# A change to a kernel

A Trainium2 kernel in raw Bass. Each change is traced through the code before it is run; then its result is given, and at the end why.

## The inputs

From the reference program:

~~~python
D_MODEL = 1024
BATCH = 1
SEQ = 1024
DEPTH = 1
DSA_HEADS = D_MODEL // 128
DSA_HEAD_DIM = 64
DSA_LATENT = D_MODEL // 8
IDX_HEADS = 4
IDX_DIM = 32
TOPK_MAX = 256
DIFF_HEADS = D_MODEL // 256
DIFF_QK_DIM = 64
DIFF_V_DIM = 2 * DIFF_QK_DIM
DSA_OUT = DSA_HEADS * DSA_HEAD_DIM
DIFF_OUT = DIFF_HEADS * DIFF_V_DIM
MIX_WIDTH = DSA_OUT + DIFF_OUT
IN_SPLITS = (DSA_HEADS * DSA_HEAD_DIM,
             DSA_LATENT,
             IDX_HEADS * IDX_DIM,
             IDX_DIM,
             IDX_HEADS,
             DIFF_HEADS * 2 * DIFF_QK_DIM,
             DIFF_HEADS * 2 * DIFF_QK_DIM,
             DIFF_HEADS * DIFF_V_DIM)
IN_WIDTH = sum(IN_SPLITS)
Q_BLOCK = 128
N_GROUPS = 4
EXPERTS_PER_GROUP = 8
N_EXPERTS = N_GROUPS * EXPERTS_PER_GROUP
EXPERT_TOPK = 2
D_EXPERT = D_MODEL // 4
EPS = 1e-6
kernel_name = "hybrid_dsa_diffattn_hmoe_block"
_drawn_inputs = setup_inputs
def setup_inputs(seed: int = 0) -> dict:
    key = jax.random.key(seed)
    ks = jax.random.split(key, 26)
    f32 = jnp.float32
    D = D_MODEL
    def nrm(k, shape, std):
        return jax.random.normal(k, shape, f32) * std
    def gain(k, shape):
        return 1.0 + 0.05 * jax.random.normal(k, shape, f32)
    return {
        "x": nrm(ks[0], (BATCH, SEQ, D), 1.0),
        "c": nrm(ks[1], (BATCH, D), 1.0),
        "w_ada": nrm(ks[2], (DEPTH, D, 6 * D), 0.5 * D ** -0.5),
        "b_ada": nrm(ks[3], (DEPTH, 6 * D), 0.02),
        "g_attn": gain(ks[4], (DEPTH, D)),
        "w_in": nrm(ks[5], (DEPTH, D, IN_WIDTH), D ** -0.5),
        "g_kv": gain(ks[6], (DEPTH, DSA_LATENT)),
        "w_uk": nrm(ks[7], (DEPTH, DSA_HEADS, DSA_LATENT, DSA_HEAD_DIM), DSA_LATENT ** -0.5),
        "w_uv": nrm(ks[8], (DEPTH, DSA_HEADS, DSA_LATENT, DSA_HEAD_DIM), DSA_LATENT ** -0.5),
        "lam_q1": nrm(ks[9], (DEPTH, DIFF_QK_DIM), 0.1),
        "lam_k1": nrm(ks[10], (DEPTH, DIFF_QK_DIM), 0.1),
        "lam_q2": nrm(ks[11], (DEPTH, DIFF_QK_DIM), 0.1),
        "lam_k2": nrm(ks[12], (DEPTH, DIFF_QK_DIM), 0.1),
        "g_sub": gain(ks[13], (DEPTH, DIFF_V_DIM)),
        "w_out": nrm(ks[14], (DEPTH, MIX_WIDTH, D), MIX_WIDTH ** -0.5),
        "g_moe": gain(ks[15], (DEPTH, D)),
        "w_group": nrm(ks[16], (DEPTH, D, N_GROUPS), D ** -0.5),
        "b_group": nrm(ks[17], (DEPTH, N_GROUPS), 0.01),
        "w_router": nrm(ks[18], (DEPTH, D, N_EXPERTS), D ** -0.5),
        "b_router": nrm(ks[19], (DEPTH, N_EXPERTS), 0.01),
        "w_gate": nrm(ks[20], (DEPTH, N_EXPERTS, D, D_EXPERT), D ** -0.5),
        "w_up": nrm(ks[21], (DEPTH, N_EXPERTS, D, D_EXPERT), D ** -0.5),
        "w_down": nrm(ks[22], (DEPTH, N_EXPERTS, D_EXPERT, D), D_EXPERT ** -0.5),
        "g_final": gain(ks[23], (D,)),
    }
def setup_inputs(seed=0):
    import zlib
    import numpy as np
    out = dict(_drawn_inputs(seed))
    spreads = {}
    factors = {'g_kv': 7.386,
     'lam_q1': 8.0,
     'lam_k1': 8.0,
     'lam_k2': 43.744,
     'g_sub': 5.134,
     'g_moe': 3.457,
     'b_group': 8.0,
     'b_router': 8.0,
     'lam_q2': 8.0}
    for name, (base, spread) in spreads.items():
        noise = np.random.default_rng([zlib.crc32(name.encode()), seed]).standard_normal(out[name].shape)
        drawn = base * np.exp(spread * noise) if base else spread * noise
        out[name] = __import__('jax').numpy.asarray(drawn.astype(out[name].dtype))
    for name, factor in factors.items():
        out[name] = (out[name] * factor).astype(out[name].dtype)
    return out
~~~

## The kernel

This version passes the check below. Parts that the changes do not touch are left out, as marked.

~~~python
import math
from contextlib import ExitStack
import concourse.bass as bass
from concourse import mybir
F32 = mybir.dt.float32
I32 = mybir.dt.int32
U32 = mybir.dt.uint32
BF16 = mybir.dt.bfloat16
ALU = mybir.AluOpType
ACT = mybir.ActivationFunctionType
AX_X = mybir.AxisListType.X
P = 128
BANK = 512
# ... lines 14 to 16 left out
    kind, _, t = tile_at(i)
    step = 4 if kind == "diff" else 2
# ... lines 19 to 36 left out
def hybrid_layer(nc, x, c, w_ada, b_ada, g_attn, w_in, g_kv, w_uk, w_uv, lam_q1, lam_k1, lam_q2, lam_k2,
                 g_sub, w_out, g_moe, w_group, b_group, w_router, b_router, w_gate, w_up, w_down, g_final, out):
    _, S, D = x.shape
    T = S // P
    KC = D // P
    _, NH, LAT, DH = w_uk.shape
# ... lines 43 to 45 left out
    NE = w_router.shape[2]
    EPG = NE // NG
    NR = NG + NE
# ... lines 49 to 52 left out
    OFF_FQ = OFF_LAT + LAT + IH * ID + ID + IH
    NIDX = OFF_FQ - OFF_LAT
    DIFF = (w_in.shape[2] - OFF_FQ) // 3
    NDIFF = DIFF // DV
    TOPK = min(256, S // 4)
    T0 = TOPK // P
    EPS = 1e-6
# ... lines 60 to 74 stand in the diff
    KV = NH + T
    SLABS = [8, 9, 12, 13] + list(range(8)) + [10, 11, 14, 15]
    KV_FROM = 10
    UNITS = 4
    NA = 2 * UNITS * T
    GROUPS = [0]
# ... lines 81 to 98 stand in the diff
    for t in sel_tiles:
        sc_off[t] = at
        at += P * (t + 1)
    SCW = at
    NS = len(sel_tiles)
    ONACT = 2
# ... lines 105 to 111 stand in the diff
            return ctx.enter_context(nc.sbuf_tensor(name, shape, dt))
        def sem(name):
            return ctx.enter_context(nc.semaphore(name))
        class Chain:
            def __init__(self, eng, s):
                self.eng, self.s, self.base, self.n = eng, s, 0, 0
            def __call__(self, ins):
                ins.then_inc(self.s, 1)
                self.n += 1
                self.eng.wait_ge(self.s, self.base + self.n)
# ... lines 122 to 127 left out
        HT = sb("HT", [P, KC, S])
        QKV = sb("QKV", [P, 6 * 4096])
        X = sb("X", [P, 8192])
        SC = sb("SC", [P, SCW])
        BIAS = sb("BIAS", [P, 3, S])
        R = sb("R", [P, S])
        ident = sb("ident", [P, P])
        ones = sb("ones", [P, P])
        not_before = sb("not_before", [P, P])
# ... lines 137 to 142 stand in the diff
        gcol = sb("gcol", [P, KC])
# ... lines 144 to 172 left out
        logits = sb("logits", [P, T, NR])
# ... lines 174 to 181 stand in the diff
        PS = ctx.enter_context(nc.psum_tensor("PS", [P, 8, BANK], F32))
# ... lines 183 to 191 left out
        XT = X[:, :].rearrange("p (t d) -> p t d", t=T)
        iqT = X[:, 0:S]
        ikT = X[:, S:2 * S]
# ... lines 195 to 201 stand in the diff
        vf = QKV[:, 5 * 4096:6 * 4096]
        HF = HT[:, :, :].rearrange("p k n -> p (k n)")
        sc_buf = [X[:, 2 * S * n:2 * S * (n + 1)].rearrange("p (m n) -> p m n", m=2) for n in range(4)]
        PT = [a.rearrange("p (g n) -> p g n", g=4) for a in (HF[:, 0:2048], QKV[:, 5 * 4096:5 * 4096 + 2048])]
# ... lines 206 to 230 left out
        consts, pchain = sem("consts"), sem("pchain")
# ... lines 232 to 238 left out
        ranked, place_done = sem("ranked"), sem("place_done")
# ... lines 240 to 246 left out
        xt_ps, xt_act, mod_done, aff_act, aff_dve = (
            sem(n) for n in ("xt_ps", "xt_act", "mod_done", "aff_act", "aff_dve"))
# ... lines 249 to 256 left out
        dchain, sel_done = sem("dchain"), sem("sel_done")
# ... lines 258 to 263 left out
        op_ps, x2_done, x2_sq, x2_rstd, h2_done = (
            sem(n) for n in ("op_ps", "x2_done", "x2_sq", "x2_rstd", "h2_done"))
        h2_out = [sem(f"h2_out{i}") for i in range(2)]
        h2T_ps, h2T_sb, lg_ps, lg_sb = (sem(n) for n in ("h2T_ps", "h2T_sb", "lg_ps", "lg_sb"))
        route_exp, e2_in, sel_ps, sel_in = (
            sem(n) for n in ("route_exp", "e2_in", "sel_ps", "sel_in"))
        oh_done, route_done = sem("oh_done"), sem("route_done")
        gu_in = [sem(f"gu_in{i}") for i in range(RING)]
        dn_in = [sem(f"dn_in{i}") for i in range(RING)]
        xg_in = [sem(f"xg_in{i}") for i in range(2)]
        y_out = [sem(f"y_out{i}") for i in range(2)]
        idx_done, t_ps, t_sb, gu_ps, sg_done, hid_done, ht_ps, ht_sb, dn_ps, y_sb, rows_out = (
            sem(n) for n in ("idx_done", "t_ps", "t_sb", "gu_ps", "sg_done", "hid_done", "ht_ps",
                             "ht_sb", "dn_ps", "y_sb", "rows_out"))
        yg_in = [sem(f"yg_in{i}") for i in range(T)]
# ... lines 279 to 283 left out
        WGU = [w.rearrange("p (g c n) -> p c g n", g=2, c=KC) for w in gu_at]
        WDN = [w.rearrange("p (c n) -> p c n", c=2) for w in dn_at]
        xg = [HF[:, 1024 * i:1024 * (i + 1)] for i in range(2)]
        hgT = [HF[:, 2048 + 1024 * i:3072 + 1024 * i] for i in range(2)]
        ysb = [HF[:, 4096 + 1024 * i:5120 + 1024 * i] for i in range(2)]
# ... lines 289 to 292 left out
        hidT = [HF[:, 7424 + 256 * i:7680 + 256 * i] for i in range(2)]
        gfin = BIAS[:, 2, :]
        yg = [[QKV[:, D * (2 * i + k):D * (2 * i + k + 1)] for k in range(2)] for i in range(T)]
        rbig = [HF[:, T * NE * i:T * NE * (i + 1)].rearrange("p (t e) -> p t e", t=T) for i in range(14)]
        pick = BIAS[:, 0, 0:2 * T * NE].rearrange("p (k t e) -> p k t e", k=2, t=T)
        chosen = BIAS[:, 0, 512:512 + T * NE].rearrange("p (t e) -> p t e", t=T)
# ... lines 299 to 307 stand in the diff
        wg_d = w_gate[0].rearrange("e (p c) n -> e p (c n)", c=KC)
# ... lines 309 to 312 left out
        def gate_up_load(sp, e, b):
            for dst, src in ((gu_at[b][:, 0:2048], wg_d), (gu_at[b][:, 2048:4096], wu_d)):
                sp.dma_start(dst, src[bass.ds(e, 1)].rearrange("o p n -> (o p) n")).then_inc(gu_in[b], 16)
# ... lines 316 to 322 stand in the diff
        @block.sync
        def _(sp):
            sp.dma_start(vrows[0:MODC, :], b_ada[0, 0:2 * D].rearrange("(j p) -> j p", p=P)).then_inc(vec_in, 16)
# ... lines 326 to 336 left out
            def slab_load(i):
                at = P * SLABS[i] + (OFF_FQ - NH * DH if SLABS[i] >= 4 else 0)
                if i >= 2:
                    sp.wait_ge(pj_ps, 2 * (i - 1))
                sp.dma_start(WS[:, i % 2], win_d[:, :, at:at + P]).then_inc(ws_in[i % 2], 16)
# ... lines 342 to 346 left out
            for i in range(4):
                sp.wait_ge(part_ps, i + 1)
                ada_load(4 + i)
                if i == 1:
                    sp.wait_ge(xt_ps, 2 * KC)
                    for n in range(2):
                        slab_load(n)
            for r in range(NROW):
# ... lines 355 to 360 left out
                    b_load(r + 2)
# ... lines 362 to 372 stand in the diff
            sp.dma_start(wo, w_out[0].rearrange("(k p) n -> p k n", p=P)).then_inc(wo_in, 16)
# ... lines 374 to 381 left out
            for t in range(T):
                sp.dma_start(XT[:, t, :], x_d[t]).then_inc(x_in[min(t, 1)], 16)
                if t == 0:
                    for r in range(1, 4):
                        sp.dma_start(mod_rows[r], mod_dram[:, D * r:D * (r + 1)].partition_broadcast(P).rearrange(
# ... lines 387 to 456 stand in the diff
            sp.wait_ge(fin_out, 16 * T)
        @block.gpsimd
        def _(pool):
            link = Chain(pool, pchain)
            pool.memset(ident[:, :], 0.0).then_inc(pchain, 1)
# ... lines 462 to 464 left out
            pool.affine_select(out=ident[:, :], in_=ident[:, :], compare_op=ALU.not_equal, fill=1.0, base=0,
                               pattern=[[-1, P]], channel_multiplier=1).then_inc(consts, 1)
            pool.memset(ones[:, :], 1.0).then_inc(consts, 1)
            pool.affine_select(out=not_before[:, :], in_=not_before[:, :], compare_op=ALU.is_ge, fill=-1.0, base=-1,
                               pattern=[[1, P]], channel_multiplier=-1).then_inc(consts, 1)
            pool.memset(neghalf[:, :], -0.5).then_inc(consts, 1)
# ... lines 471 to 477 stand in the diff
            pool.iota(tok[:, :], pattern=[[P, T]], base=0, channel_multiplier=1,
                      allow_small_or_imprecise_dtypes=True).then_inc(consts, 1)
            link(pool.iota(R[:, :], pattern=[[1, S]], base=P - S, channel_multiplier=-1,
                           allow_small_or_imprecise_dtypes=True))
            pool.affine_select(out=R[:, :], in_=R[:, :], compare_op=ALU.is_ge, fill=NEG, base=S - P,
                               pattern=[[-1, S]], channel_multiplier=1).then_inc(consts, 1)
# ... lines 484 to 486 left out
            for half in range(2):
                pool.wait_ge(sq_done, T // 2 * (half + 1))
                rstd(T // 2 * half, T // 2, D).then_inc(rstd_done, 1)
            pool.wait_ge(wi_in, 16)
            for k in range(4):
                pool.tensor_copy(WIK[:, :, ID * k:ID * (k + 1)], WI[:, :, LAT + IH * ID:LAT + IH * ID + ID]
# ... lines 493 to 500 stand in the diff
                pool.wait_ge(ix_acc, IH * (i + 1))
                diag = SC[:, sc_off[t] + P * t:sc_off[t] + P * (t + 1)]
                pool.affine_select(out=diag, in_=diag, compare_op=ALU.is_ge, fill=LOW, base=0,
                                   pattern=[[-1, P]], channel_multiplier=1).then_inc(ix_mask, 1)
# ... lines 505 to 515 left out
            for i, t in enumerate(sel_tiles):
                w = P * (t + 1)
                sc = SC[:, sc_off[t]:sc_off[t] + w]
                above, _, run = (a[:, 0:w] for a in sel_tmp[i % 2])
# ... lines 520 to 530 left out
            for t in range(T):
                pool.wait_ge(x2_sq, t + 1)
                rstd(2 * T + t, 1, D).then_inc(x2_rstd, 1)
            def gather(n):
# ... lines 535 to 551 stand in the diff
                                   first_tok[:, i:i + T].unsqueeze(2).to_broadcast([P, T, NT]), ALU.mult
                                   ).then_inc(tok_high, 1)
# ... lines 554 to 575 stand in the diff
                pool.wait_ge(fin_sq, T // 2 + 2 * k + 2)
                rstd(3 * T + T // 2 + 2 * k, 2, D).then_inc(fin_rstd, 1)
        @block.scalar
        def _(act):
            act.wait_ge(cols_sb, 1)
            act.activation(cexp[:, :], cols[:, MODC:MODC + KC], ACT.Exp, scale=-1.0).then_inc(cexp_done, 1)
# ... lines 582 to 731 left out
            for t in range(T):
# ... lines 733 to 737 left out
                for h in range(2):
# ... lines 739 to 741 left out
# ... lines 742 to 748 stand in the diff
            act.wait_ge(e2_in, 1)
            act.activation(rt[:, 3, :], rt[:, 3, :], ACT.Exp).then_inc(route_exp, 1)
            def ev_t(e, b):
# ... lines 752 to 754 left out
                act.activation(hgT[b], PS[:, 0:2, :].rearrange("p a n -> p (a n)"), ACT.Copy).then_inc(t_sb, 1)
# ... lines 756 to 760 left out
            def ev_h(e, b):
# ... lines 762 to 764 left out
                act.activation(hidT[b], PS[:, 4 + 3 * b, 0:DE], ACT.Copy).then_inc(ht_sb, 1)
# ... lines 766 to 768 left out
            for n in range(NSTEP):
                ev_h(n, n % 2)
                if n + 1 < NSTEP:
                    ev_sg(n + 1, (n + 1) % 2)
                if n + 2 < NSTEP:
# ... lines 774 to 783 stand in the diff
# ... lines 784 to 792 left out
        def _(dve):
# ... lines 794 to 801 left out
            dve.tensor_copy(cact32[:, :, :], cact[:, :].unsqueeze(2).to_broadcast([P, KC, 32])).then_inc(cact_done, 1)
# ... lines 803 to 978 left out
            def sub_norm(h):
# ... lines 980 to 982 left out
                for k in range(4):
                    dve.scalar_tensor_tensor(out=osb[:, P * k:P * (k + 1)], in0=PS[:, 6 + h % 2, P * k:P * (k + 1)],
# ... lines 985 to 991 stand in the diff
# ... lines 992 to 1049 left out
            for t in range(T + 1):
# ... lines 1051 to 1068 left out
                if t >= 1:
# ... lines 1070 to 1072 left out
                    if t == T:
                        dve.wait_ge(op_ps, 2 * T)
                        dve.memset(ovc[:, 10, :], 0.0).then_inc(dchain, 1)
# ... lines 1076 to 1088 left out
            dve.wait_ge(op_ps, 2 * T)
            ri, past = rbig[6], rbig[7]
# ... lines 1091 to 1105 stand in the diff
                                          key_col))
            dve.tensor_scalar(junk_e, key_e[0:NE, :], key_col, 0.0, ALU.is_gt, ALU.add, accum_out=place_col
# ... lines 1108 to 1128 stand in the diff
            link.n += 1
            link(dve.tensor_scalar(ni, ni, 7, None, ALU.arith_shift_right))
# ... lines 1131 to 1137 stand in the diff
            link(dve.scalar_tensor_tensor(out=jump, in0=ov_base, scalar=float(P), in1=jump, op0=ALU.mult,
                                          op1=ALU.subtract))
            link(dve.tensor_tensor(past, past, by_expert(jump), ALU.mult))
            link(dve.tensor_tensor(ri, ri, past, ALU.add))
            link(dve.tensor_tensor(pair, pick, ri.unsqueeze(1).to_broadcast([P, 2, T, NE]), ALU.mult))
            dve.tensor_reduce(rt[:, 7:9, :], pair, AX_X, ALU.add).then_inc(place_done, 1)
            dve.wait_ge(place_done, 1)
            link(dve.tensor_copy(slot[:, :, :], rt[:, 7:9, :]))
            dve.tensor_scalar(tile_int, slot[:, :, :], 7, None, ALU.arith_shift_right).then_inc(dchain, 1)
            dve.tensor_scalar(row_int, slot[:, :, :], P - 1, None, ALU.bitwise_and).then_inc(dchain, 1)
            link.n += 2
            dve.wait_ge(dchain, link.base + link.n)
            dve.tensor_copy(tile_of.rearrange("p (k t) -> p k t", k=2), tile_int).then_inc(dchain, 1)
            dve.tensor_copy(row_of.rearrange("p (k t) -> p k t", k=2), row_int).then_inc(dchain, 1)
            link.n += 2
            dve.wait_ge(dchain, link.base + link.n)
# ... lines 1154 to 1162 left out
            link(dve.tensor_reduce(pg, gx[:, :, :], AX_X, ALU.add))
# ... lines 1164 to 1170 stand in the diff
            link(dve.tensor_scalar(ovx[:, 0:NOV], ovx[:, 0:NOV], float(NE - 1), None, ALU.min))
            link(dve.tensor_copy(ovx[:, NOV:NOV + 1], ov_end[:, NE - 1:NE]))
            link(dve.tensor_copy(ovi[:, 0:NOV + 1], ovx[:, 0:NOV + 1]))
# ... lines 1174 to 1178 left out
            dve.sem_inc(route_done, 1)
# ... lines 1180 to 1188 left out
            def ev_y(e, b, stored):
                dve.wait_ge(dn_ps, e + 1)
                dve.wait_ge(y_out[b], stored * 16)
                dve.tensor_tensor(ysb[b], PS[:, 5:7, :].rearrange("p a n -> p (a n)"), rows[3], ALU.mult
                                  ).then_inc(y_sb, 1)
            ev_hid(0, 0)
            for n in range(NSTEP):
                if n + 1 < NSTEP:
                    ev_hid(n + 1, (n + 1) % 2)
# ... lines 1198 to 1207 stand in the diff
            for t in range(T):
                y1, y2 = yg[t]
                dve.wait_ge(yg_in[t], 32)
# ... lines 1211 to 1214 left out
            for t in range(T):
                dve.wait_ge(fin_rstd, 1 if t < T // 2 else t // 2)
                dve.scalar_tensor_tensor(out=XT[:, t, :], in0=XT[:, t, :], scalar=ss[:, 3 * T + t:3 * T + t + 1],
# ... lines 1218 to 1224 stand in the diff
            def turn_x(half):
                pe.wait_ge(xn_done, 4 * half + 4)
                for j in range(KC):
# ... lines 1228 to 1233 left out
                    end.then_inc(xt_ps, 1)
# ... lines 1235 to 1450 left out
            for t in range(T + 2):
# ... lines 1452 to 1482 left out
                if t >= 2:
# ... lines 1484 to 1486 left out
                    pe.matmul(PS[:, 7, NE * q:NE * (T + 1)], ones[:, :],
                              new.unsqueeze(1).to_broadcast([P, T + 1 - q, NE]), start=(q == 0), stop=False)
# ... lines 1489 to 1500 stand in the diff
                pe.wait_ge(oh_done, i // 4 + 1)
                end = pe.matmul(PS[:, 2, 0:2 * NT], row_is[:, i, :], tile_tok[:, i, :, :], start=(i == 0),
                                 stop=(i == 2 * T - 1))
            end.then_inc(sel_ps, 1)
            pe.wait_ge(route_done, 1)
            def turn_rows(e, b, arrived):
                pe.wait_ge(xg_in[b], arrived)
                if not isinstance(e, int) or e >= 1:
                    pe.wait_ge(t_sb, e)
                for c_ in range(KC):
# ... lines 1511 to 1528 stand in the diff
                if not isinstance(e, int) or e >= 2:
                    pe.wait_ge(ht_sb, e - 1)
                for c_ in range(2):
# ... lines 1532 to 1554 stand in the diff
            for n in range(NSTEP):
                turn_hidden(n, n % 2)
                if n + 1 < NSTEP:
                    gate_up(n + 1, (n + 1) % 2, *weights_of(n + 1))
                if n + 2 < NSTEP:
                    turn_rows(n + 2, n % 2, 16 * (n // 2 + 2))
# ... lines 1561 to 1576 stand in the diff
# ... lines 1577 to 1582 left out
    for name in _INS:
        a = _np.ascontiguousarray(inputs[name])
        arrays[f"in_{name}_dram"] = a
        args.append(nc.dram_tensor(f"in_{name}_dram", a.shape, _mybir.dt.from_np(a.dtype), kind="ExternalInput").ap())
    shape = inputs["x"].shape
    args.append(nc.dram_tensor("out_0_dram", shape, _mybir.dt.float32, kind="ExternalOutput").ap())
# ... lines 1589 to 1591 left out
~~~

## The check

Each version is built for the chip and then run in the instruction-level simulator with its race detector on. The run must end, and the outputs must be finite and agree with the reference within bounds. A version can fail by a data race, a semaphore race, a deadlock, NaN or inf, wrong values, a read of memory that it has not written, or a refusal by the build. The simulator fills memory that was never written with NaN and refuses most reads of bytes that still belong to an earlier tile.

## Change 1, to the kernel above

~~~diff
--- before.py
+++ after.py
@@ -60,15 +60,15 @@
     LAM0 = 0.8 - 0.6 * math.exp(0.0)
     NEG = -1e30
     LOW = -3.0e38
-    FIXED = 4
-    WIDE = 10
-    PAIRS = (NE - FIXED - WIDE) // 2
-    EXTRA = 3
+    FIXED = 2
+    CAPS = [5, 5] + [10, 5, 5, 4, 4, 4] + [3] * 8 + [2] * 6 + [1] * 10
+    SEQ = [0, 1, 16, 31, 18, 28, 20, 21, 26, 24, 3, 14, 11, 12, 9, 23, 6, 4, 17, 10, 13, 19, 5, 25, 7, 27, 15, 2, 8, 30, 22, 29]
+    ROWS = 32
     RING = 5
-    NOV = 21
-    BODY = FIXED + WIDE + PAIRS
-    NSTEP = BODY + EXTRA
-    NT = BODY + NOV
+    NOV = 24
+    CHUNKS = [a for a in SEQ for _ in range(CAPS[a])]
+    NSTEP = len(CHUNKS) // 4
+    NT = NSTEP + NOV
     MODC = 2 * KC
     NROW = 6 * D // BANK - 4
     HALVES = 2 * (3 * DIFF + NH * DH) // P
@@ -81,18 +81,18 @@
     for i in range(NA):
         GROUPS.append(GROUPS[-1] + len(groups_of(i)))
     assert HALVES == 32 and KV == 16 and D == 1024 and S == 1024 and DH == 64 and QD == 64 and DV == 128 and LAT == 128
-    wide = iter(range(FIXED, FIXED + WIDE))
-    paired = iter(range(FIXED + WIDE, BODY))
-    order = list(range(FIXED))
-    while len(order) < BODY:
-        order += [a for a in (next(wide, None), next(paired, None)) if a is not None]
-    order += list(range(BODY, NSTEP))
-    first_w, at = [], 0
-    for tile in order:
-        first_w.append(at)
-        at += 2 if FIXED + WIDE <= tile < BODY else 1
-    first_w.append(at)
-    assert NSTEP % 2 == 0 and (NOV - EXTRA) % 2 == 0
+    parts, last_use = [], {}
+    for n in range(NSTEP):
+        four = CHUNKS[4 * n:4 * n + 4]
+        for a in four:
+            last_use[SEQ.index(a)] = n
+        if len(set(four)) == 1:
+            parts.append([(SEQ.index(four[0]), 0, 4)])
+        elif four[0] == four[1] and four[2] == four[3]:
+            parts.append([(SEQ.index(four[0]), 0, 2), (SEQ.index(four[2]), 2, 2)])
+        else:
+            parts.append([(SEQ.index(a), g, 1) for g, a in enumerate(four)])
+    assert len(CHUNKS) % 8 == 0 and NOV % 2 == 0 and sorted(SEQ) == list(range(NE)) and SEQ[:FIXED] == list(range(FIXED))
     assert NH == 2 * UNITS and NDIFF == UNITS and DE == 256 and NE == 32 and NG == 4 and T0 == 2
     sel_tiles = list(range(T0, T))
     sc_off, at = {}, 0
@@ -105,7 +105,7 @@
     ONDVE = NS - ONACT
     h2_dram = nc.dram_tensor("h2_rows", [S, D], F32, kind="Internal").ap()
     mod_dram = nc.dram_tensor("modulation_row", [1, NROW * BANK], F32, kind="Internal").ap()
-    y_dram = nc.dram_tensor("expert_rows", [NT * P, D], F32, kind="Internal").ap()
+    y_dram = nc.dram_tensor("expert_rows", [2 * S, D], F32, kind="Internal").ap()
     ctx = ExitStack()
     with ctx:
         def sb(name, shape, dt=F32):
@@ -137,6 +137,8 @@
         iota_p = sb("iota_p", [P, P])
         iota_t = sb("iota_t", [P, NT])
         tok = sb("tok", [P, T])
+        tok1 = sb("tok1", [P, 1])
+        tables = sb("tables", [P, 2, NE])
         first_tok = sb("first_tok", [P, 2 * T])
         mrows = sb("mrows", [3 * KC, P])
         mcol = sb("mcol", [P, 3 * KC])
@@ -174,8 +176,9 @@
         rt = sb("rt", [P, 14, T])
         falling = sb("falling", [P, NE])
         lst = sb("lst", [P, NT], I32)
+        dst_rows = sb("dst_rows", [P, NT], I32)
         slot = sb("slot", [P, 2, T], I32)
-        idx = sb("idx", [P, 2], I32)
+        idx = sb("idx", [P, 4], I32)
         eid = sb("eid", [P, NE], I32)
         tie = sb("tie", [P, NE])
         ovi = sb("ovi", [P, NOV + 2], I32)
@@ -195,7 +198,6 @@
         ckvT, ckv = X[:, 0:S], X[:, 2 * S:3 * S]
         RL = X[:, 3 * S:5 * S].rearrange("p (a n) -> p a n", a=2)
         WS = X[:, 5 * S:7 * S].rearrange("p (a j n) -> p a j n", a=2, j=KC)
-        zero_rows = X[:, 7 * S:8 * S]
         k_at = {"dsa": 0, "diff": 4 * 4096}
         q_at = {"dsa": 2 * 4096, "diff": 3 * 4096}
         vd = QKV[:, 4096:2 * 4096].rearrange("p (t n) -> p t n", t=T)
@@ -299,9 +301,10 @@
         em, fell, gk = BIAS[:, 0, 768:768 + NE], BIAS[:, 0, 800:800 + NE], BIAS[:, 0, 832:832 + NG]
         row_is = HF[:, 4096:4096 + P * T].bitcast(BF16).rearrange("p (i n) -> p i n", i=2 * T)
         tile_is = HF[:, 5120:5120 + NT * T].bitcast(BF16).rearrange("p (i n) -> p i n", i=2 * T)
-        tile_tok = HF[:, 5504:5504 + 2 * NT * T].bitcast(BF16).rearrange("p (i a n) -> p i a n", i=2 * T, a=2)
-        row_of, tile_of = HF[:, 6208:6208 + 2 * T], HF[:, 6224:6224 + 2 * T]
-        low_ids = HF[:, 6246:6246 + NT]
+        tile_tok = HF[:, 5520:5520 + 2 * NT * T].bitcast(BF16).rearrange("p (i a n) -> p i a n", i=2 * T, a=2)
+        row_of, tile_of = HF[:, 6272:6272 + 2 * T], HF[:, 6288:6288 + 2 * T]
+        low_ids, twice = (HF[:, 6304 + NT * i:6304 + NT * (i + 1)] for i in range(2))
+        ids = logits[:, 0:2, :].rearrange("p t n -> p (t n)")[:, 0:NT]
         ovt = HF[:, 4096:4096 + NE * (NOV + 1)].rearrange("p (j e) -> p j e", e=NE)
         ovx = HF[:, 7000:7000 + NOV + 1]
         ovc = HF[:, 7040:7040 + 12 * NE].rearrange("p (a e) -> p a e", e=NE)
@@ -316,7 +319,7 @@
         def down_load(sp, e, b):
             sp.dma_start(dn_at[b], wd_d[bass.ds(e, 1)].rearrange("o p n -> (o p) n")).then_inc(dn_in[b], 16)
         eid_done = sem("eid_done")
-        passed, zero_done, fill_out = sem("passed"), sem("zero_done"), sem("fill_out")
+        passed, tables_set = sem("passed"), sem("tables_set")
         def settle(eng):
             eng.sem_inc(passed, 1)
         block = ctx.enter_context(nc.Block())
@@ -362,11 +365,8 @@
                 if r == 5:
                     slab_load(2)
             slab_load(3)
-            sp.wait_ge(zero_done, 1)
-            for j in range(NSTEP, NT):
-                sp.dma_start(y_dram[j * P:(j + 1) * P, :], zero_rows).then_inc(fill_out, 16)
-                if 4 + j - NSTEP < HALVES // 2:
-                    slab_load(4 + j - NSTEP)
+            for i in range(4, HALVES // 2):
+                slab_load(i)
             sp.dma_start(wgr[:, :, 0:NG], w_group[0].rearrange("(j p) n -> p j n", p=P)).then_inc(wgr_in, 16)
             sp.dma_start(wgr[:, :, NG:NR], w_router[0].rearrange("(j p) n -> p j n", p=P)).then_inc(wgr_in, 16)
             sp.wait_ge(qk_done, NA)
@@ -387,70 +387,56 @@
                             "p o n -> p (o n)")).then_inc(mod_rows_in, 16)
                     sp.dma_start(gmoe, g_moe.partition_broadcast(P).rearrange("p o n -> p (o n)")
                                  ).then_inc(mod_rows_in, 16)
-            for e in range(2):
+            for e in range(FIXED):
                 gate_up_load(sp, e, e)
                 down_load(sp, e, e)
             for t in range(T):
-                if t == T - 2:
-                    sp.wait_ge(op_ps, 2 * T)
-                    gate_up_load(sp, 2, 2)
-                    down_load(sp, 2, 2)
                 sp.wait_ge(h2_done, t + 1)
                 sp.dma_start(h2_dram[P * t:P * (t + 1), :], h2[:, t % 2, :]).then_inc(h2_out[t % 2], 16)
-            gate_up_load(sp, 3, 3)
-            down_load(sp, 3, 3)
-            def store(n, row, b):
-                sp.wait_ge(y_sb, n + 1)
-                sp.dma_start(y_dram[bass.ds(row, P), :], ysb[b]).then_inc(y_out[b], 16)
             def expert_of(w):
-                step = max(n for n in range(NSTEP) if first_w[n] <= w)
-                tile, half = order[step], w - first_w[step]
-                if tile >= BODY:
-                    sp.wait_ge(route_done, 2)
-                    return sp.value_load(ovi[0:1, tile - BODY:tile - BODY + 1], min_val=0, max_val=NE - 1)
-                r = tile if tile < FIXED + WIDE else 2 * tile - FIXED - WIDE + half
                 sp.wait_ge(eid_done, 1)
-                return sp.value_load(eid[0:1, r:r + 1], min_val=0, max_val=NE - 1)
-            def after(step):
-                return range(first_w[step] + RING, min(first_w[step + 1] + RING, first_w[NSTEP]))
+                return sp.value_load(eid[0:1, SEQ[w]:SEQ[w] + 1], min_val=0, max_val=NE - 1)
+            def freed(n):
+                return [w for w in range(RING, NE) if last_use[w - RING] == n]
+            for w in range(FIXED, RING - 1):
+                gate_up_load(sp, expert_of(w), w)
+                down_load(sp, expert_of(w), w)
             for i in range(2):
                 sp.wait_ge(h2_out[i], 16 * (T // 2))
-            for w in range(FIXED, RING):
-                gate_up_load(sp, expert_of(w), w)
-                sp.wait_ge(place_done, 1)
-                down_load(sp, expert_of(w), w)
+            gate_up_load(sp, expert_of(RING - 1), RING - 1)
+            sp.wait_ge(place_done, 1)
+            down_load(sp, expert_of(RING - 1), RING - 1)
             for n in range(NSTEP + 1):
                 if n < NSTEP:
                     sp.wait_ge(gu_ps, n + 1)
-                    for w in after(n):
+                    for w in freed(n):
                         gate_up_load(sp, expert_of(w), w % RING)
                 if n >= 1:
                     sp.wait_ge(dn_ps, n)
-                    for w in after(n - 1):
+                    for w in freed(n - 1):
                         down_load(sp, expert_of(w), w % RING)
-                    store(n - 1, order[n - 1] * P, (n - 1) % 2)
             sp.wait_ge(route_done, 2)
             n_ov = sp.value_load(ovi[0:1, NOV:NOV + 1], min_val=0, max_val=NOV)
             def overflow_load(j, b):
                 e = sp.value_load(ovi[0:1, bass.ds(j, 1)], min_val=0, max_val=NE - 1)
                 gate_up_load(sp, e, b)
                 down_load(sp, e, b)
-            with sp.If(n_ov > EXTRA):
+            with sp.If(n_ov > 0):
                 for j in range(2):
-                    with sp.If(n_ov > EXTRA + j):
-                        overflow_load(EXTRA + j, j)
-                with sp.Fori(0, (NOV - EXTRA) // 2) as i:
+                    with sp.If(n_ov > j):
+                        overflow_load(j, j)
+                with sp.Fori(0, NOV // 2) as i:
                     for b in range(2):
-                        with sp.If(n_ov > 2 * i + (b + EXTRA)):
-                            store(2 * i + (NSTEP + b), (2 * i + (NSTEP + b)) * P, b)
+                        with sp.If(n_ov > 2 * i + b):
+                            sp.wait_ge(y_sb, 2 * i + (NSTEP + b + 1))
                             settle(sp)
-                            with sp.If(n_ov > 2 * i + (b + EXTRA + 2)):
-                                overflow_load(2 * i + (b + EXTRA + 2), b)
-                            sp.wait_ge(y_out[b], i * 16 + 16 * (NSTEP // 2 + 1))
-                            settle(sp)
-            for b in range(2):
-                sp.wait_ge(y_out[b], 16 * (NSTEP // 2))
-            sp.sem_inc(rows_out, 1)
+                            with sp.If(n_ov > 2 * i + (b + 2)):
+                                overflow_load(2 * i + (b + 2), b)
+            sp.wait_ge(rows_out, 1)
+            for t in range(T):
+                for k in range(2):
+                    row = S * k + P * t
+                    sp.dma_start(yg[t][k], y_dram[row:row + P, :]).then_inc(yg_in[t], 16)
             for t in range(T):
                 sp.wait_ge(fin_done, t + 1)
                 sp.dma_start(out[0, P * t:P * (t + 1), :], XT[:, t, :]).then_inc(fin_out, 16)
@@ -471,7 +457,9 @@
             pool.memset(part32[:, :], 1.0 / 32).then_inc(consts, 1)
             pool.iota(iota_p[:, :], pattern=[[1, P]], base=0, channel_multiplier=0,
                       allow_small_or_imprecise_dtypes=True).then_inc(consts, 1)
-            pool.iota(first_tok[:, :], pattern=[[0, 2], [P, T]], base=0, channel_multiplier=0,
+            pool.iota(tok1[:, :], pattern=[[0, 1]], base=1, channel_multiplier=1,
+                      allow_small_or_imprecise_dtypes=True).then_inc(consts, 1)
+            pool.iota(first_tok[:, :], pattern=[[S, 2], [P, T]], base=0, channel_multiplier=0,
                       allow_small_or_imprecise_dtypes=True).then_inc(consts, 1)
             pool.iota(iota_t[:, :], pattern=[[1, NT]], base=0, channel_multiplier=0,
                       allow_small_or_imprecise_dtypes=True).then_inc(consts, 1)
@@ -493,8 +481,9 @@
                                  ).then_inc(wcopy, 1)
             pool.tensor_copy(WD[:, :, 0:LAT], WI[:, :, 0:LAT]).then_inc(wcopy, 1)
             pool.tensor_copy(WD[:, :, LAT:LAT + IH], WI[:, :, NIDX - IH:NIDX]).then_inc(wcopy, 1)
-            pool.wait_ge(xt_ps, 2 * KC)
-            pool.memset(zero_rows, 0.0).then_inc(zero_done, 1)
+            for a in range(NE):
+                pool.memset(tables[:, 0, a:a + 1], float(ROWS * CAPS[a])).then_inc(tables_set, 1)
+                pool.memset(tables[:, 1, a:a + 1], float(ROWS * CHUNKS.index(a))).then_inc(tables_set, 1)
             pool.wait_ge(lat_sq, T)
             rstd(T, T, LAT).then_inc(lat_rstd, 1)
             for i, t in enumerate(sel_tiles):
@@ -535,17 +524,28 @@
                 if n >= 2:
                     pool.wait_ge(t_ps, n - 1)
                 pool.indirect_dma_start(out=xg[n % 2], out_offset=None, in_=h2_dram,
-                                        in_offset=bass.IndirectOffsetOnAxis(
-                                            ap=lst[:, order[n]:order[n] + 1].bitcast(U32), axis=0)
-                                        ).then_inc(xg_in[n % 2], 16)
-            def overflow_gather(n, i, b):
+                                        in_offset=bass.IndirectOffsetOnAxis(ap=lst[:, n:n + 1].bitcast(U32), axis=0),
+                                        bounds_check=S - 1, oob_is_err=False).then_inc(xg_in[n % 2], 16)
+            def scatter(n):
+                pool.wait_ge(y_sb, n + 1)
+                pool.indirect_dma_start(out=y_dram, out_offset=bass.IndirectOffsetOnAxis(
+                                            ap=dst_rows[:, n:n + 1].bitcast(U32), axis=0), in_=ysb[n % 2], in_offset=None,
+                                        bounds_check=2 * S - 1, oob_is_err=False).then_inc(y_out[n % 2], 16)
+            def overflow_rows(n, i, b):
                 pool.wait_ge(t_ps, n - 1)
                 pool.tensor_copy(idx[:, b:b + 1], lst[:, bass.ds(n, 1)]).then_inc(idx_done, 1)
-                pool.wait_ge(idx_done, 2 * i + (b + 1))
+                pool.tensor_copy(idx[:, b + 2:b + 3], dst_rows[:, bass.ds(n, 1)]).then_inc(idx_done, 1)
+                pool.wait_ge(idx_done, 4 * i + 2 * (b + 1))
                 settle(pool)
                 pool.indirect_dma_start(out=xg[b], out_offset=None, in_=h2_dram,
-                                        in_offset=bass.IndirectOffsetOnAxis(ap=idx[:, b:b + 1].bitcast(U32), axis=0)
-                                        ).then_inc(xg_in[b], 16)
+                                        in_offset=bass.IndirectOffsetOnAxis(ap=idx[:, b:b + 1].bitcast(U32), axis=0),
+                                        bounds_check=S - 1, oob_is_err=False).then_inc(xg_in[b], 16)
+                pool.wait_ge(y_sb, n + 1)
+                settle(pool)
+                pool.indirect_dma_start(out=y_dram, out_offset=bass.IndirectOffsetOnAxis(
+                                            ap=idx[:, b + 2:b + 3].bitcast(U32), axis=0), in_=ysb[b], in_offset=None,
+                                        bounds_check=2 * S - 1, oob_is_err=False).then_inc(y_out[b], 16)
+                pool.wait_ge(y_out[b], i * 16 + 16 * (NSTEP // 2 + 1))
             for i in (0, T):
                 pool.wait_ge(tile_is_done, i // T + 1)
                 pool.tensor_tensor(tile_tok[:, i:i + T, 1, :], tile_is[:, i:i + T, :],
@@ -554,22 +554,23 @@
             pool.wait_ge(route_done, 1)
             for i in range(2):
                 pool.wait_ge(h2_out[i], 16 * (T // 2))
-            for n in range(NSTEP):
+            for n in range(4):
                 gather(n)
             pool.wait_ge(route_done, 2)
+            for n in range(NSTEP):
+                if n + 4 < NSTEP:
+                    gather(n + 4)
+                scatter(n)
             n_ov = pool.value_load(ovi[0:1, NOV:NOV + 1], min_val=0, max_val=NOV)
-            with pool.If(n_ov > EXTRA):
-                with pool.Fori(0, (NOV - EXTRA) // 2) as i:
+            with pool.If(n_ov > 0):
+                with pool.Fori(0, NOV // 2) as i:
                     for b in range(2):
-                        with pool.If(n_ov > 2 * i + (b + EXTRA)):
-                            overflow_gather(2 * i + (NSTEP + b), i, b)
-            pool.wait_ge(rows_out, 1)
-            for t in range(T):
-                for k in range(2):
-                    pool.indirect_dma_start(out=yg[t][k], out_offset=None, in_=y_dram,
-                                            in_offset=bass.IndirectOffsetOnAxis(
-                                                ap=slot[:, k, t:t + 1].bitcast(U32), axis=0)
-                                            ).then_inc(yg_in[t], 16)
+                        with pool.If(n_ov > 2 * i + b):
+                            overflow_rows(2 * i + (NSTEP + b), i, b)
+                            settle(pool)
+            for b in range(2):
+                pool.wait_ge(y_out[b], 16 * (NSTEP // 2))
+            pool.sem_inc(rows_out, 1)
             pool.wait_ge(fin_sq, T // 2)
             rstd(3 * T, T // 2, D).then_inc(fin_rstd, 1)
             for k in range(2):
@@ -742,7 +743,7 @@
                     act.activation(h2T[:, t % 2, BANK * h:BANK * (h + 1)], PS[:, 4 + h, :], ACT.Copy).then_inc(h2T_sb, 1)
             for i in (0, T):
                 act.wait_ge(tile_is_done, i // T + 1)
-                act.activation(tile_tok[:, i:i + T, 0, :], tile_is[:, i:i + T, :], ACT.Copy, scale=tok[:, 0:1]
+                act.activation(tile_tok[:, i:i + T, 0, :], tile_is[:, i:i + T, :], ACT.Copy, scale=tok1[:, 0:1]
                                ).then_inc(tok_low, 1)
             act.wait_ge(sel_in, T)
             act.activation(gx[:, :, :], gx[:, :, :], ACT.Exp).then_inc(route_exp, 1)
@@ -774,10 +775,10 @@
                     ev_t(n + 2, n % 2)
             act.wait_ge(route_done, 2)
             n_ov = act.value_load(ovi[0:1, NOV:NOV + 1], min_val=0, max_val=NOV)
-            with act.If(n_ov > EXTRA):
-                with act.Fori(0, (NOV - EXTRA) // 2) as i:
+            with act.If(n_ov > 0):
+                with act.Fori(0, NOV // 2) as i:
                     for b in range(2):
-                        with act.If(n_ov > 2 * i + (b + EXTRA)):
+                        with act.If(n_ov > 2 * i + b):
                             n = 2 * i + (NSTEP + b)
                             ev_t(n, b)
                             ev_sg(n, b)
@@ -985,7 +986,6 @@
                                              scalar=orstd[:, h % 2, k:k + 1], in1=gsub[:, :], op0=ALU.mult,
                                              op1=ALU.mult).then_inc(o_done, 1)
             dve.wait_ge(sel_done, NS)
-            dve.wait_ge(fill_out, 16 * (NOV - EXTRA))
             for i in range(3):
                 for m in range(2):
                     score(i, m)
@@ -1091,15 +1091,15 @@
             pm, pair = ovc[0:NE, 11, :], HF[:, 0:2 * T * NE].rearrange("p (k t e) -> p k t e", k=2, t=T)
             flat = lambda a: a.rearrange("p t e -> p (t e)")
             n_ov, ov_end, ov_base, key_e, cap, base, jump = (ovc[:, i, :] for i in (0, 1, 2, 3, 5, 6, 7))
+            cap_base = ovc[:, 5:7, :].rearrange("p a e -> p (a e)")
             ni, junk_e = ovc[:, 8, :].bitcast(I32), ovc[0:NE, 9, :]
-            key_col, place_col = (ovx[0:NE, i:i + 1] for i in range(2))
+            key_col, place_col, cap_col, base_col = (ovx[0:NE, i:i + 1] for i in range(4))
             tile_int, row_int = rbig[8][:, 0:2, 0:T].bitcast(I32), rbig[8][:, 2:4, 0:T].bitcast(I32)
             def by_expert(a):
                 return a.unsqueeze(1).to_broadcast([P, T, NE])
             dve.wait_ge(sel_ps, 1)
             rank = PS[:, 7, 0:T * NE].rearrange("p (t e) -> p t e", t=T)
             count = PS[:, 7, T * NE:(T + 1) * NE]
-            place = PS[:, 0, 0:NE]
             link(dve.scalar_tensor_tensor(out=key_e[0:NE, :], in0=count[0:NE, :], scalar=float(NE), in1=tie[0:NE, :],
                                           op0=ALU.mult, op1=ALU.add))
             link(dve.tensor_tensor_reduce(junk_e, key_e[0:NE, :], ident[0:NE, 0:NE], 1.0, 0.0, ALU.mult, ALU.add,
@@ -1108,21 +1108,17 @@
                               ).then_inc(ranked, 1)
             dve.wait_ge(ranked, 1)
             dve.tensor_scalar(pm, iota_t[0:NE, 0:NE], place_col, None, ALU.is_equal).then_inc(ranked, 1)
+            dve.wait_ge(ranked, 2)
+            dve.wait_ge(tables_set, 2 * NE)
+            for i, col in enumerate((cap_col, base_col)):
+                dve.tensor_tensor_reduce(ovc[0:NE, 4 * i, :], pm, tables[0:NE, i, :], 1.0, 0.0, ALU.mult, ALU.add, col).then_inc(ranked, 1)
             dve.tensor_tensor(e2, v2, v1, ALU.subtract).then_inc(e2_in, 1)
             dve.wait_ge(sel_ps, 2)
-            dve.tensor_scalar(cap, place, float(FIXED + WIDE), 64.0, ALU.is_lt, ALU.mult).then_inc(dchain, 1)
-            dve.tensor_scalar(base, place, float(FIXED + WIDE), None, ALU.min).then_inc(dchain, 1)
-            link.n += 2
-            dve.wait_ge(dchain, link.base + link.n)
-            dve.tensor_scalar(cap, cap, 64.0, None, ALU.add).then_inc(dchain, 1)
-            dve.tensor_tensor(base, base, place, ALU.add).then_inc(dchain, 1)
-            link.n += 2
-            dve.wait_ge(dchain, link.base + link.n)
+            dve.tensor_copy(eid[:, :], PS[:, 1, 0:NE]).then_inc(eid_done, 1)
             dve.wait_ge(sel_ps, 3)
-            dve.tensor_copy(eid[:, :], PS[:, 1, 0:NE]).then_inc(eid_done, 1)
+            link(dve.tensor_copy(cap_base, PS[:, 0, 0:2 * NE]))
             dve.tensor_tensor(past, rank, by_expert(cap), ALU.is_ge).then_inc(dchain, 1)
-            dve.tensor_scalar(base, base, 64.0, None, ALU.mult).then_inc(dchain, 1)
-            link.n += 2
+            link.n += 1
             link(dve.scalar_tensor_tensor(out=ni, in0=count, scalar=float(P - 1), in1=cap, op0=ALU.add,
                                           op1=ALU.subtract))
             dve.tensor_tensor(ri, rank, by_expert(base), ALU.add).then_inc(dchain, 1)
@@ -1131,7 +1127,7 @@
             link(dve.tensor_scalar(n_ov, ni, 0.0, None, ALU.max))
             link(dve.tensor_tensor_scan(ov_end, ovc[:, 10, :], n_ov, 0.0, ALU.add, ALU.add))
             dve.tensor_tensor(ov_base, ov_end, n_ov, ALU.subtract).then_inc(dchain, 1)
-            dve.scalar_tensor_tensor(out=jump, in0=cap, scalar=float(-BODY * P), in1=base, op0=ALU.add, op1=ALU.add
+            dve.scalar_tensor_tensor(out=jump, in0=cap, scalar=float(-NSTEP * P), in1=base, op0=ALU.add, op1=ALU.add
                                      ).then_inc(dchain, 1)
             link.n += 2
             dve.wait_ge(dchain, link.base + link.n)
@@ -1164,7 +1160,12 @@
             link(dve.reciprocal(pg, pg))
             dve.wait_ge(sel_ps, 4)
             link(dve.tensor_copy(low_ids, PS[:, 2, 0:NT]))
-            dve.tensor_tensor(lst[:, :], low_ids, PS[:, 2, NT:2 * NT], ALU.add).then_inc(route_done, 1)
+            link(dve.scalar_tensor_tensor(out=ids, in0=low_ids, scalar=-1.0, in1=PS[:, 2, NT:2 * NT], op0=ALU.add,
+                                          op1=ALU.add))
+            link(dve.tensor_scalar(twice, ids, float(S), float(-S), ALU.is_ge, ALU.mult))
+            dve.tensor_tensor(lst[:, :], ids, twice, ALU.add).then_inc(route_done, 1)
+            dve.tensor_copy(dst_rows[:, :], ids).then_inc(dchain, 1)
+            link.n += 1
             link(dve.tensor_tensor(ovt, ov_end.unsqueeze(1).to_broadcast([P, NOV + 1, NE]),
                                    iota_t[:, 0:NOV + 1].unsqueeze(2).to_broadcast([P, NOV + 1, NE]), ALU.is_le))
             link(dve.tensor_reduce(ovx[:, 0:NOV + 1], ovt, AX_X, ALU.add))
@@ -1198,10 +1199,10 @@
                 ev_y(n, n % 2, n // 2)
             dve.wait_ge(route_done, 2)
             n_ov = dve.value_load(ovi[0:1, NOV:NOV + 1], min_val=0, max_val=NOV)
-            with dve.If(n_ov > EXTRA):
-                with dve.Fori(0, (NOV - EXTRA) // 2) as i:
+            with dve.If(n_ov > 0):
+                with dve.Fori(0, NOV // 2) as i:
                     for b in range(2):
-                        with dve.If(n_ov > 2 * i + (b + EXTRA)):
+                        with dve.If(n_ov > 2 * i + b):
                             ev_hid(2 * i + (NSTEP + b), b)
                             ev_y(2 * i + (NSTEP + b), b, i + NSTEP // 2)
             dve.wait_ge(gf_in, 16)
@@ -1218,7 +1219,7 @@
                                          in1=gfin, op0=ALU.mult, op1=ALU.mult).then_inc(fin_done, 1)
         @block.tensor
         def _(pe):
-            pe.wait_ge(consts, 10)
+            pe.wait_ge(consts, 11)
             pe.wait_ge(vec_in, 16 * 3)
             nv = MODC + 2 * KC
             pe.transpose(PS[:, 6, 0:nv], vrows, ident[0:nv, 0:nv]).then_inc(cols_ps, 1)
@@ -1489,12 +1490,14 @@
                     end = pe.matmul(PS[:, 7, NE * q:NE * (q + 1)], not_before[:, :], new, start=False,
                                      stop=(q == T - 1))
             end.then_inc(sel_ps, 1)
-            pe.wait_ge(ranked, 1)
-            pe.matmul(PS[:, 0, 0:NE], ovx[0:NE, 1:2].to_broadcast([NE, P]), ident[0:NE, 0:NE], start=True, stop=True
-                      ).then_inc(sel_ps, 1)
             pe.wait_ge(ranked, 2)
             pe.matmul(PS[:, 1, 0:NE], tok[0:NE, 0:1].to_broadcast([NE, P]), ovc[0:NE, 11, :], start=True, stop=True
                       ).then_inc(sel_ps, 1)
+            for i in range(2):
+                pe.wait_ge(ranked, 3 + i)
+                end = pe.matmul(PS[:, 0, NE * i:NE * (i + 1)], ovx[0:NE, 2 + i:3 + i].to_broadcast([NE, P]),
+                                 ident[0:NE, 0:NE], start=True, stop=True)
+            end.then_inc(sel_ps, 1)
             for i in range(2 * T):
                 pe.wait_ge(tok_low, i // T + 1)
                 pe.wait_ge(tok_high, i // T + 1)
@@ -1511,18 +1514,17 @@
                     end = pe.transpose(PS[:, c_ // 4, P * (c_ % 4):P * (c_ % 4 + 1)],
                                         xg[b].rearrange("p (k c) -> p c k", c=KC)[:, c_, :], ident[:, :])
                 end.then_inc(t_ps, 1)
-            def gate_up(e, b, ws, arrived):
+            def gate_up(e, b, parts, arrived):
                 pe.wait_ge(t_sb, e + 1)
-                for w, count in zip(ws, arrived):
+                for w, count in arrived:
                     pe.wait_ge(gu_in[w], 2 * count)
                 if not isinstance(e, int) or e >= 2:
                     pe.wait_ge(hid_done, e - 1)
-                wd = P // len(ws)
                 for c_ in range(KC):
-                    for h, w in enumerate(ws):
-                        end = pe.matmul(PS[wd * h:wd * (h + 1), 2 + b, :],
-                                         hgT[b][:, P * c_ + wd * h:P * c_ + wd * (h + 1)], WGU[w][:, c_, :, :],
-                                         start=(c_ == 0), stop=(c_ == KC - 1))
+                    for w, g, size in parts:
+                        at = slice(ROWS * g, ROWS * (g + size))
+                        end = pe.matmul(PS[at, 2 + b, :], hgT[b][:, P * c_ + at.start:P * c_ + at.stop],
+                                         WGU[w][:, c_, :, :], start=(c_ == 0), stop=(c_ == KC - 1))
                 end.then_inc(gu_ps, 1)
             def turn_hidden(e, b):
                 pe.wait_ge(hid_done, e + 1)
@@ -1532,23 +1534,22 @@
                     end = pe.transpose(PS[:, 4 + 3 * b, P * c_:P * (c_ + 1)],
                                         hid[b].rearrange("p (k c) -> p c k", c=2)[:, c_, :], ident[:, :])
                 end.then_inc(ht_ps, 1)
-            def down_proj(e, b, ws, arrived):
+            def down_proj(e, b, parts, arrived):
                 pe.wait_ge(ht_sb, e + 1)
-                for w, count in zip(ws, arrived):
+                for w, count in arrived:
                     pe.wait_ge(dn_in[w], count)
                 if not isinstance(e, int) or e >= 1:
                     pe.wait_ge(y_sb, e)
-                wd = P // len(ws)
                 for h in range(2):
                     for c_ in range(2):
-                        for q, w in enumerate(ws):
-                            end = pe.matmul(PS[wd * q:wd * (q + 1), 5 + h, :],
-                                             hidT[b][:, P * c_ + wd * q:P * c_ + wd * (q + 1)],
+                        for w, g, size in parts:
+                            at = slice(ROWS * g, ROWS * (g + size))
+                            end = pe.matmul(PS[at, 5 + h, :], hidT[b][:, P * c_ + at.start:P * c_ + at.stop],
                                              WDN[w][:, c_, BANK * h:BANK * (h + 1)], start=(c_ == 0), stop=(c_ == 1))
                 end.then_inc(dn_ps, 1)
             def weights_of(n):
-                ws = range(first_w[n], first_w[n + 1])
-                return [w % RING for w in ws], [16 * (w // RING + 1) for w in ws]
+                return ([(w % RING, g, size) for w, g, size in parts[n]],
+                        sorted({(w % RING, 16 * (w // RING + 1)) for w, _, _ in parts[n]}))
             turn_rows(0, 0, 16)
             gate_up(0, 0, *weights_of(0))
             turn_rows(1, 1, 16)
@@ -1561,16 +1562,16 @@
                 down_proj(n, n % 2, *weights_of(n))
             pe.wait_ge(route_done, 2)
             n_ov = pe.value_load(ovi[0:1, NOV:NOV + 1], min_val=0, max_val=NOV)
-            with pe.If(n_ov > EXTRA):
-                with pe.Fori(0, (NOV - EXTRA) // 2) as i:
+            with pe.If(n_ov > 0):
+                with pe.Fori(0, NOV // 2) as i:
                     for b in range(2):
-                        with pe.If(n_ov > 2 * i + (b + EXTRA)):
+                        with pe.If(n_ov > 2 * i + b):
                             n = 2 * i + (NSTEP + b)
                             turn_rows(n, b, i * 16 + 16 * (NSTEP // 2 + 1))
-                            arrived = i * 16 + 16 * (len(range(b, first_w[NSTEP], RING)) + 1)
-                            gate_up(n, b, [b], [arrived])
+                            arrived = i * 16 + 16 * (len(range(b, NE, RING)) + 1)
+                            gate_up(n, b, [(b, 0, 4)], [(b, arrived)])
                             turn_hidden(n, b)
-                            down_proj(n, b, [b], [arrived])
+                            down_proj(n, b, [(b, 0, 4)], [(b, arrived)])
 _INS = ["x", "c", "w_ada", "b_ada", "g_attn", "w_in", "g_kv", "w_uk", "w_uv", "lam_q1", "lam_k1", "lam_q2", "lam_k2",
         "g_sub", "w_out", "g_moe", "w_group", "b_group", "w_router", "b_router", "w_gate", "w_up", "w_down", "g_final"]
 def kernel(**inputs):
~~~

### Trace

1. The hunks in order.
 - Constants: FIXED 4 to 2; CAPS, SEQ, ROWS=32, NOV=24, CHUNKS; NSTEP, NT; `parts` and `last_use`.
 - DRAM: `y_dram` becomes [2*S, D].
 - SBUF: adds `tok1`, `tables`, `dst_rows`; `idx` grows to 4; `zero_rows` goes.
 - HF views: `tile_tok`, `row_of`, `tile_of`, `low_ids` move; `twice` is new; `ids` lies over `logits`.
 - Semaphores: `zero_done` and `fill_out` go, `tables_set` comes.
 - SP: no zero fill or row stores; weight loads follow `freed`; it loads `yg` plainly.
 - Pool: `tok1` iota, `first_tok` step S, 64 memsets, bounded gathers, scatters, `rows_out`.
 - ACT: scale `tok1`; overflow tests against 0.
 - DVE: cap/base through `tables`, `ids`/`twice`/`lst`/`dst_rows`.
 - PE: consts 11, reordered small matmuls, 32-row parts.

2. Constants. CAPS has 2+6+8+6+10 = 32 entries and sums to 10+32+24+12+10 = 88. So NSTEP=22, NT=46, 88%8=0, and SEQ is a permutation beginning 0,1. Both asserts hold. Steps: 0 is place 0 four times; 1 is 0,1,1,1; 2 is 1,1,16,16; 3 is 31,18,18,28; 12 is 4,17,17,10; 18 and 19 are place 2; 21 is 8,30,22,29.

3. Ring. Can a step need a slot still in use? Step 3 needs w=3,4,5. w=5 uses slot 0 and `freed(1)` loads it, because w=0 last serves step 1. SP waits `gu_ps` 2 first, and `dn_ps` 2 for the down half. Step 21 needs w=28..31, four slots. The waits `16 * (w // RING + 1)` match one down load and two gate/up loads per turn. Slots 0 and 1 get seven turns each, and overflow expects `len(range(b, NE, RING)) + 1` = 8. This closes.

4. Early loads. w=2,3 are loaded before the `h2_out` waits, but `expert_of` waits `eid_done`, which follows the routing matmuls. Routing does not wait on these loads, and the h2 stores were issued earlier. Slot 4's down half keeps `place_done`. There is no cycle.

5. Consts. Printed increments are ident, ones, not_before, neghalf, part32, iota_p, tok1, first_tok, iota_t, tok, R: 11. PE waits 11 before its first transpose. Hidden waits of other engines are not shown. ACT reads `tok1` only after `tile_is_done`, far behind PE work.

6. Ranking. `ranked` goes 1 (place), 2 (pm), 3 and 4 (cap_col, base_col). DVE waits 2 and `tables_set` 64 before reading `pm` and `tables`; 32*2 memsets supply 64. PE makes eid in bank 1 (`sel_ps` 2), then cap and base in bank 0 columns 0..63 (`sel_ps` 3). The second `start=True` clears bits, not data. DVE reads bank 1 while PE writes bank 0, which are different banks. The Trainium skill states that matmuls complete in program order, so one increment on the last suffices. DVE waits 3 before `cap_base`. The junk rows 0 and 4 of `ovc` are written before that wait.

7. Chain counts. `link(cap_base)`; `past` with `link.n += 1`; `link(ni)`; `ri` with the retained `link.n += 1`; the shift. Each increment has its count. Later `dst_rows` adds one and `link(ovt)` waits for it, so `dst_rows` precedes `route_done` 2, which scatter waits for.

8. Slots. base = 32*CHUNKS.index(place). An overflow slot is rank+base+ov_base*128-(cap-2816+base) = rank-cap+128*(22+ov_base). This is correct.

9. Identifiers. Low is p+1 (at most 128); high is S*k+128t (at most 1920 = 15*128). Both are exact in bf16. `ids` is their sum minus 1, and -1 for an empty row. `twice` subtracts 1024 for k=1. So `lst` is a token and `dst_rows` is S*k+token, the row that `yg[t][k]` later reads. An empty row gives 0xFFFFFFFF under `bitcast(U32)`, above both bounds, with `oob_is_err=False`: skipped. Every chosen pair has one slot, so all 2048 rows are written provided overflow stays within 24 tiles.

10. HF extents: row_is 4096..5120, tile_is to 5488, tile_tok 5520..6256, row_of 6272, tile_of 6288..6304, low_ids to 6350, twice to 6396, ovt to 4896, ovx 7000..7025, ovc 7040..7424. These do not overlap while live; ovt follows `sel_ps` 4. `ids` needs 46 of 72 columns.

11. Skipped gather rows. What does `xg` hold there? HF[0:2048] was written on all partitions earlier, by `pair`, `ri` and `past` among others, so it is not unwritten. Steps 0 and 1 will likely have empty rows, since expert 0 averages 64 tokens against 160. Old slot numbers, in the thousands, then enter the gate matmul and give gate values in the hundreds. If lines 756 to 760 use Exp, that could overflow to inf. Each such row affects only its own output partition provided the transposes move data exactly, and its scatter is skipped. The last contents of rbig 2 to 5 and the activation form are left out. This is a risk, not a demonstrated failure.

12. Main pool loop. Gathers 0..3 need at most `t_ps` 2, supplied by the PE prologue. Trip 0: gather 4 waits `t_ps` 3 (turn_rows 2 in PE trip 0, before any scatter is needed); scatter 0 waits `y_sb` 1. Trip 10: gather 14 waits `t_ps` 13. Trip 21 only scatters, on `y_sb` 22. `ev_y(n)` waits `y_out[b]` = 16*(n//2), so `ysb` is not overwritten early and each semaphore has one scatter in flight. No cycle.

13. Are scatters n and n+1 a DRAM race? They may overlap in time, but the named rows are disjoint. A detector going by real addresses finds nothing; one charging the whole of `y_dram` would object. The printed lines do not settle which.

14. Overflow. idx waits 4i+2(b+1), matching two copies per trip. Gather waits `t_ps` n-1, scatter waits `y_sb` n+1, then `y_out` 16*(i+12): 11 main plus i+1. DVE asks 16*(i+11). SP waits `y_sb` before reloading a slot. Afterwards pool waits 176 on both and raises `rows_out`, which orders the plain `yg` loads.

15. 32-row parts. PSUM outputs start at 0, 32, 64 or 96 in one bank. The Trainium skill allows those column starts and says the zero region is bank times written quadrants, so four `start=True` groups do not clear one another.

16. Removed fill. The `zero_done` and `fill_out` waits leave with their producers. Slabs 4..15 still wait `pj_ps`. SBUF growth is small.

17. Weighing. No ordering or index fault was found. The riskiest new access is the gather with skipped rows; the matching skipped scatter on `dst_rows` keeps those rows out of `y_dram`. Inf on the way is the main residual risk, then the scatter overlap. The forecast is a pass.

Verdict before the run: it passes the check (chance of passing: 66 in 100).

### Result

The version passed the check. It also gave the right result on a Trainium2 chip.

## Why change 1 passed

A near version failed with a data race:

~~~text
RaceCondition: Single-core race (core 0)
WRITE(HT) without proper synchronization with prior op READ(HT) which is DVE instruction #1254, but this WRITE is only synchronized with DVE instructions through #1253.
Prior Instruction I-5732 : DVE TensorCopy out=[dt.int32@dst_rows_set:[[46, 128], [1, 46]]] in=[dt.float32@HT_set+6350:[[8192, 128], [1, 46]]]  update:S[dchain]++1
Current Instruction I-3152 : ACT Activation wait:S[gu_ps]>=1 out=[dt.float32@HT_set+6144:[[8192, 128], [1, 256]]] in=[dt.float32@PS_set+1024:[[4096, 128], [1, 256]], 0, 1, 0] func=ActivationFunctionType.Sigmoid  update:S[sg_done]++1
~~~

From that version to this one:

~~~diff
--- before.py
+++ after.py
@@ -304,5 +304,6 @@
         tile_tok = HF[:, 5520:5520 + 2 * NT * T].bitcast(BF16).rearrange("p (i a n) -> p i a n", i=2 * T, a=2)
         row_of, tile_of = HF[:, 6272:6272 + 2 * T], HF[:, 6288:6288 + 2 * T]
-        low_ids, ids, twice = (HF[:, 6304 + NT * i:6304 + NT * (i + 1)] for i in range(3))
+        low_ids, twice = (HF[:, 6304 + NT * i:6304 + NT * (i + 1)] for i in range(2))
+        ids = logits[:, 0:2, :].rearrange("p t n -> p (t n)")[:, 0:NT]
         ovt = HF[:, 4096:4096 + NE * (NOV + 1)].rearrange("p (j e) -> p j e", e=NE)
         ovx = HF[:, 7000:7000 + NOV + 1]
~~~

The easiest break is the scratch of the row lists. `dve.tensor_tensor(lst[:, :], ids, twice, ALU.add).then_inc(route_done, 1)` releases the experts: Pool gathers after `route_done` 1, and the chain through `xg_in`, `t_ps`, `t_sb` and `gu_ps` lets ACT write its Sigmoid result. The next DVE line, `dve.tensor_copy(dst_rows[:, :], ids).then_inc(dchain, 1)`, still reads `ids`; only `route_done` 2 follows that copy.

In the near version `ids` was HF 6350 to 6396. The message names the pair: the copy (#1254) reading 6350, and the Sigmoid writing 6144 to 6400, ordered only through #1253, which is likely the `lst` add. The passing version puts `ids` in `logits[:, 0:2, :]`, which the Sigmoid write does not touch. `low_ids` (6304 to 6350) and `twice` (now 6350 to 6396) still lie under that write, but their last reads end no later than the `lst` add, so `route_done` 1 covers them.

The rule, from the code and the message: a semaphore does not cover a read that comes later than its producer on the same engine. Earlier readers of `logits` are left out; the run passed.

The trace in hindsight. Steps 7 and 10 come nearest. Step 7 orders `dst_rows` before `route_done` 2, but no step asks what may write HF between `route_done` 1 and that copy, so the near fault was missed; step 10 only counts the columns of `ids`.

Step 11 holds in "expert 0 averages 64 tokens against 160": 64 is the mean over all 32 experts (2048/32). Place 0 has to be expert 0, whatever its load, because `for e in range(FIXED):` loads the weights of experts 0 and 1 into slots 0 and 1 before the routing is known; the lines that fill `tie`, which enters the key, are left out.

Step 11 rested on left-out lines: its Exp doubt is answered by the message, which shows Sigmoid, and its inf fear by the pass. Step 13's doubt is settled for this run: the overlapping scatters were accepted. Step 5 leaves hidden waits unseen.

To carry over. When a list's increment releases other engines and one more instruction after it reads the same scratch, check which later buffers alias that scratch and whether their writers wait for the last reader or only for the earlier increment.
